# A change to a kernel

A Trainium2 kernel in raw Bass. Each change is traced through the code before it is run; then its result is given, and at the end why.

## The inputs

From the reference program:

~~~python
D_MODEL = 1024
BATCH = 1
SEQ = 512
DEPTH = 2
N_MIXERS = 2
HEAD_DIM = 128
N_MAIN_HEADS = 12
N_MEM_HEADS = 4
N_MEM = 256
INNER = (N_MAIN_HEADS + N_MEM_HEADS) * HEAD_DIM
MAIN_W = N_MAIN_HEADS * HEAD_DIM
MEM_W = N_MEM_HEADS * HEAD_DIM
RET_KEY_DIM = HEAD_DIM // 2
BLOCK_Q = 128
RET_CHUNK = 128
ROPE_BASE = 10000.0
EPS = 1e-6
NEG = -1e30
FOX_IN = 3 * MAIN_W + N_MAIN_HEADS + MEM_W + INNER
RET_IN = 2 * N_MAIN_HEADS * RET_KEY_DIM + MAIN_W + MEM_W + INNER
N_FOX = len(range(0, DEPTH, N_MIXERS))
N_RET = len(range(1, DEPTH, N_MIXERS))
DEPTH_2 = 1
DILATED_PATTERNS = ((128, 1), (512, 4), (2048, 16))
N_GROUPS = len(DILATED_PATTERNS)
HEADS_PER_GROUP = 4
N_HEADS_A = N_GROUPS * HEADS_PER_GROUP
QKV_WIDTH = N_HEADS_A * HEAD_DIM
ATTN_OUT = HEADS_PER_GROUP * HEAD_DIM
CONV_DIM = D_MODEL
CONV_WIDTH = 31
D_FF = 2816
FFN_CONV_WIDTH = 3
N_BUCKETS = 32
MAX_DISTANCE = 2048
IN_WIDTH = 3 * QKV_WIDTH + 2 * CONV_DIM + 2 * D_MODEL
RMS_EPS = 1e-6
LN_EPS = 1e-5
def setup_inputs(seed=0):
    out = dict(first_inputs(seed))
    for name, value in second_inputs(seed + 1).items():
        if name != "x":
            out[name + "_2"] = value
    return out
def setup_inputs(seed=0):
    import zlib
    import numpy as np
    out = dict(_drawn_inputs(seed))
    spreads = {}
    factors = {'mem_norm_g': 8.0, 'b_gate_2': 8.0, 'conv_ln_b_2': 3.381, 'ffn_conv_b_2': 3.38}
    for name, (base, spread) in spreads.items():
        noise = np.random.default_rng([zlib.crc32(name.encode()), seed]).standard_normal(out[name].shape)
        drawn = base * np.exp(spread * noise) if base else spread * noise
        out[name] = __import__('jax').numpy.asarray(drawn.astype(out[name].dtype))
    for name, factor in factors.items():
        out[name] = (out[name] * factor).astype(out[name].dtype)
    return out
~~~

## The kernel

This version passes the check below. Parts that the changes do not touch are left out, as marked.

~~~python
from contextlib import ExitStack
from typing import NamedTuple
import concourse.bass as bass
import numpy as np
from concourse import mybir
F32 = mybir.dt.float32
F32R = mybir.dt.float32r
BF16 = mybir.dt.bfloat16
ALU = mybir.AluOpType
ACT = mybir.ActivationFunctionType
AX = mybir.AxisListType.X
P = 128
S = 512
D = 1024
KC = D // P
NT = S // P
NMEM = 256
MT = NMEM // P
HEADS = 12
# ... lines 20 to 31 left out
JOINED = 4
CONV = 31
FFC = 3
D_FF = 2816
FC = D_FF // P
REACH = 640
BUCKETS = 32
TAPS_GLU, TAPS_DIL = 12, 6
# ... lines 40 to 45 stand in the diff
    nb: int
# ... lines 47 to 54 stand in the diff
        return (self.G + k) % 2
def phases():
    out, B, G = {}, 0, 0
    for name, turns, nb, ng in (
        ("forget", 1, 1, 1), ("fox", HEADS, 4, 4), ("mem0", MEM_HEADS, 4, 4), ("wo0", KC // 2, 4, 2),
        ("ret", HEADS // 2, 6, 6), ("mem1", MEM_HEADS, 4, 4), ("wo1", KC // 2, 4, 2),
        ("glu", KC, 2, 2), ("dil", 1, 9 * JOINED, 9 * JOINED), ("mix", KC, 4, 4),
        ("out", KC // 2, 2, 2), ("up", FC, 2, 2), ("down", KC // 2, 6, 2)):
# ... lines 63 to 69 left out
def build(nc, t, out):
    PH, TOTAL = phases()
    order = list(PH)
    ctx = ExitStack()
    with ctx:
        def sb(name, shape, dt=F32, scope=ctx):
            return scope.enter_context(nc.sbuf_tensor(name, shape, dt))
        def pb(name):
            return ctx.enter_context(nc.psum_tensor(name, [P, 512], F32))
        def sem(name):
            return ctx.enter_context(nc.semaphore(name))
# ... lines 81 to 94 stand in the diff
        sq = sb("sq", [P, S])
# ... lines 96 to 101 left out
        with ExitStack() as begin:
            xin = sb("xin", [P, NT, D], F32, begin)
            memin = sb("memin", [P, MT, D], F32, begin)
            vrows = sb("vrows", [V_ROWS, P], F32, begin)
            dwrows = sb("dwrows", [CONV, D], F32, begin)
# ... lines 107 to 113 stand in the diff
            Oh = sb("Oh", [P, INNER // P, S], F32R, one)
# ... lines 115 to 136 left out
        with ExitStack() as two:
# ... lines 138 to 160 left out
            with ExitStack() as mix:
                Gh = sb("Gh", [P, KC, S], F32R, mix)
                Gl = sb("Gl", [P, KC, S], F32R, mix)
                ya = sb("ya", [P, S], F32, mix)
                mixed = sb("mixed", [P, S], F32, mix)
        with ExitStack() as three:
            Y = sb("Y", [P, KC, S], F32, three)
            with ExitStack() as ending:
# ... lines 169 to 176 stand in the diff
            gw = sb("gw", [P, S], F32, three)
            ff = sb("ff", [P, S], F32, three)
        proj = [pb(f"proj{i}") for i in range(2)]
        A = [pb(f"A{i}") for i in range(4)]
        PV = pb("PV")
# ... lines 182 to 184 left out
        b_dram = nc.dram_tensor("bias_scratch", (HEADS, GROUPS * REACH), F32, kind="Internal").ap()
# ... lines 186 to 192 stand in the diff
        evac = sem("evac")
        in_x, in_mem, in_vec, in_const = sem("in_x"), sem("in_mem"), sem("in_vec"), sem("in_const")
        in_rope, in_bucket, in_c, in_btab = sem("in_rope"), sem("in_bucket"), sem("in_c"), sem("in_btab")
        in_decay = [sem(f"in_decay{e}") for e in range(2)]
        act_turn, sp_turn = sem("act_turn"), sem("sp_turn")
        c_stored, b_stored = sem("c_stored"), sem("b_stored")
        dve_own, act_own = sem("dve_own"), sem("act_own")
        consts, rb_set = sem("consts"), sem("rb_set")
        turned0 = sem("turned0")
        taken0 = sem("taken0")
        mem_sq, mem_rms, mem_scaled, mem_turned, mem_hi, mem_lo = (sem(x) for x in ("mem_sq", "mem_rms", "mem_scaled", "mem_turned", "mem_hi", "mem_lo"))
        b_made, b_out, o_last = sem("b_made"), sem("b_out"), sem("o_last")
        h_hi, h_ready = sem("h_hi"), sem("h_ready")
        sq_ready, sq2_ready, acc_done = sem("sq_ready"), sem("sq2_ready"), sem("acc_done")
        stats, rms_ready, sq2_scaled = sem("stats"), sem("rms_ready"), sem("sq2_scaled")
        f_step, f_act, c_ready = sem("f_step"), sem("f_act"), sem("c_ready")
        scores, maxed, exped, normed = sem("scores"), sem("maxed"), sem("exped"), sem("normed")
        turned, probs_out, pv_done, o_done = sem("turned"), sem("probs_out"), sem("pv_done"), sem("o_done")
        v_turned, v_out, z_tanh, gated = sem("v_turned"), sem("v_out"), sem("z_tanh"), sem("gated")
        r_scores, r_decayed, r_pv, r_ob, r_ms, r_rms, r_out = (sem(x) for x in ("r_scores", "r_decayed", "r_pv", "r_ob", "r_ms", "r_rms", "r_out"))
# ... lines 213 to 216 left out
        d_scores, d_maxed, d_exped, d_normed, d_turned, d_out, d_pv = (sem(x) for x in ("d_scores", "d_maxed", "d_exped", "d_normed", "d_turned", "d_out", "d_pv"))
# ... lines 218 to 224 left out
        def since(eng, s, value):
            if not isinstance(value, int) or value > 0:
                eng.wait_ge(s, value)
        def apart(eng, counter):
            eng.sem_inc(counter, 1)
        class Own:
# ... lines 231 to 237 left out
            def turns(self, first, last, per, i):
                self.start = self.base + self.k
                self.base, self.k, self.per = self.start + (i - first) * per, 0, per
                self.end = self.start + (last - first) * per
# ... lines 242 to 254 left out
        def source(name, i, b):
            if name == "forget":
                return w_fox, 3 * MAIN_W, 0, 8
            if name == "fox":
                return w_fox, i * P + [0, MAIN_W, 2 * MAIN_W, Z_FOX][b], 0, 8
            if name in ("mem0", "mem1"):
                L = int(name[-1])
                main, qm, zz = ((w_fox, QM_FOX, Z_FOX), (w_ret, QM_RET, Z_RET))[L]
                return ((main, i * P + qm, 0, 8), (w_kv[L], i * P, 0, 8), (w_kv[L], i * P + MEM_W, 0, 8),
                        (main, i * P + (zz + MAIN_W), 0, 8))[b]
            if name in ("wo0", "wo1"):
                return w_o[int(name[-1])], i * (2 * P) + (b % 2) * P, 8 * (b // 2), 8
            if name == "ret":
                col = i * (2 * P) + [Z_RET, Z_RET + P, V_RET, V_RET + P][b] if b < 4 else i * P + (b - 4) * HEADS * DK
                return w_ret, col, 0, 8
            if name == "glu":
                return w_win, i * P + (GLU0 + b * D), 0, 8
            if name == "dil":
                j, (g, c) = b // 9, divmod(b % 9, 3)
                return w_win, c * QKV + (g * JOINED + j) * P, 0, 8
            if name == "mix":
                return ((w_win, i * P + GATES0, 0, 8), (w_win, i * P + (GATES0 + D), 0, 8), (w_pw, i * P, 0, 8),
                        (w_ao, i * P, 0, 4))[b]
            if name == "out":
                return w_o2, i * (2 * P) + b * P, 0, 8
            if name == "up":
                return w_up, i * P + b * D_FF, 0, 8
            if name == "down":
                return w_dn, i * (2 * P) + (b // 3) * P, 8 * (b % 3), (8, 8, 6)[b % 3]
# ... lines 284 to 297 stand in the diff
            for i in range(NT):
                sp.dma_start(xin[:, i, :], t["x"][0, i * P:(i + 1) * P, :]).then_inc(in_x, 16)
            load("forget", 0, 0)
            for name in order[1:]:
                if TURNS[name] == 1:
# ... lines 303 to 315 stand in the diff
                    sp.wait_ge(o_dve, x - 3)
                else:
                    sp.wait_ge(o_act, x + 1 if x < 4 else x - 1)
                sp.dma_start(out[0, i * P:(i + 1) * P, h * S:(h + 1) * S],
                             otile[:, i, h * S:(h + 1) * S]).then_inc(stored, 16)
# ... lines 321 to 333 stand in the diff
            for c in range(FFC):
                pool.dma_start(ffrows[:, c, :], t["ffn_conv_w_2"][0, c].rearrange("(a p) -> a p", p=P)).then_inc(in_bucket, 16)
            pool.dma_start(ffrows[:, 3, :], t["ffn_conv_b_2"][0].rearrange("(a p) -> a p", p=P)).then_inc(in_bucket, 16)
            pool.memset(rb[:], 1.0).then_inc(rb_set, 1)
# ... lines 338 to 346 stand in the diff
            pool.dma_start(rcos[:], t["c_cos"]).then_inc(in_rope, 16)
            pool.dma_start(rsin[:], t["c_sin"]).then_inc(in_rope, 16)
            def fox_turn(i):
# ... lines 350 to 357 left out
                else:
                    pool.wait_ge(scores, 4 * i)
                    row = c_dram[:, bass.ds(i, 1), :].rearrange("a b n -> a (b n)")
# ... lines 361 to 375 stand in the diff
                for g in range(GROUPS):
                    w = 256 if g == 0 else S
# ... lines 378 to 432 stand in the diff
                own.settle()
                f(dst[:], src[:], ACT.Exp, scale=-0.5).then_inc(rms_ready, 1)
            for x, row, rows in (("norm_g", V_NORM, 16), ("final_norm_g", V_FINAL, 8), ("mem_norm_g", V_MEM, 8),
# ... lines 436 to 440 left out
                v = v.rearrange("a n -> (a n)") if len(v.shape) == 2 else v
# ... lines 442 to 450 stand in the diff
# ... lines 451 to 519 left out
            def ret_square(r):
# ... lines 521 to 523 left out
                f(osq, PV[:], ACT.Square).then_inc(r_ob, 1)
# ... lines 525 to 530 left out
            def ret_swap(i, b):
                ph = PH["ret"]
                act.wait_ge(w_used, ph.n(i, b) + 1)
                src = proj[ph.bank(b)]
                for a in range(4):
                    ins = f(swapped[32 * a:32 * a + 32, :], src[32 * (a ^ 1):32 * (a ^ 1) + 32, :], ACT.Copy)
                ins.then_inc(r_swap, 1)
# ... lines 538 to 562 stand in the diff
                    since(act, r_table, i * 2 + e)
                    f(ztanh[:], z[e][:], ACT.Tanh, scale=0.5).then_inc(r_tanh, 1)
            def wo_step(name, i, kk):
# ... lines 566 to 575 left out
                act.wait_ge(evac, ph.g(i, kk) + 1)
# ... lines 577 to 602 left out
# ... lines 603 to 613 stand in the diff
            with act.Fori(1, MEM_HEADS) as i:
                softmax_turn("mem1", i, i + u, "mem")
# ... lines 616 to 620 left out
# ... lines 621 to 633 stand in the diff
# ... lines 634 to 642 left out
            def d_result(h):
                act.wait_ge(d_pv, NT * (h + 1))
                f(Ah[:, h, :], PV[:], ACT.Copy).then_inc(d_hi, 1)
            def d_vtok(h, g):
                act.wait_ge(d_vturned, GROUPS * h + g + 1)
                f(dv[h % 2][g][:].rearrange("p a b -> p (a b)"), VT[:], ACT.Copy).then_inc(d_v, 1)
# ... lines 649 to 697 left out
            last = JOINED - 1
# ... lines 699 to 718 left out
            def post_square(name, c, k, gi):
                act.wait_ge(evac, gi + 1)
                act.wait_ge(acc_done, k)
# ... lines 722 to 731 stand in the diff
                f(Hh[:, c, :], X[:, c, :], ACT.Identity, scale=vec[:, V_FPRE + c:V_FPRE + c + 1]).then_inc(h_hi, 1)
                since(act, x_sq_used, c - 1)
# ... lines 734 to 738 left out
            def up_last(i):
# ... lines 740 to 742 left out
# ... lines 743 to 752 stand in the diff
                    apart(act, act_turn)
# ... lines 754 to 772 stand in the diff
                act.wait_ge(o_turned, x + 1)
                f(otile[:, i, h * S:(h + 1) * S], piece[x][:], ACT.Copy).then_inc(o_act, 1)
        @block.vector
        def _(dve):
            own = Own(dve, dve_own)
            tt, ts, stt = dve.tensor_tensor, dve.tensor_scalar, dve.scalar_tensor_tensor
            def ch(x, c):
# ... lines 780 to 785 stand in the diff
# ... lines 786 to 790 left out
            ts(vec[:, V_HALFGATE:V_HALFGATE + 16], vec[:, V_BGATE:V_BGATE + 16], 0.5, None, ALU.mult).then_inc(taken0, 1)
            for step in range(KC + 1):
# ... lines 793 to 796 left out
                if step:
                    c = step - 1
                    dve.wait_ge(h_hi, c + 1)
                    stt(Hl[:, c, :], X[:, c, :], vec[:, V_NORM + c:V_NORM + c + 1], Hh[:, c, :].bitcast(F32),
                        ALU.mult, ALU.subtract).then_inc(h_ready, 1)
            dve.wait_ge(rms_ready, 1)
# ... lines 803 to 825 left out
            tt(f_a, f_x, f_a, ALU.subtract).then_inc(f_step, 1)
# ... lines 827 to 829 left out
# ... lines 830 to 836 stand in the diff
# ... lines 837 to 840 left out
                ts(negmax, tops, -1.0, None, ALU.mult).then_inc(maxed, 1)
# ... lines 842 to 923 left out
            def ret_turn(i, before):
                ph = PH["ret"]
                for b in range(2):
                    arrived("ret", i, b)
                    since(dve, r_table, i * 2 + (b - 1))
                    tt(z[b][:], proj[ph.bank(b)][:], rms[:], ALU.mult).then_inc(evac, 1)
                    if b == 0 and before:
                        ret_decay(i * 2 - 2, 0, i - 1)
                arrived("ret", i, 2)
                tt(vT[:], proj[ph.bank(2)][:], rms[:], ALU.mult).then_inc(evac, 1)
                if before:
                    ret_decay(i * 2 - 1, 1, i - 1)
                if before:
                    ret_out(i * 2 - 2, 0)
                arrived("ret", i, 3)
                dve.wait_ge(r_vturned, i * 2 + 1)
                tt(vT[:], proj[ph.bank(3)][:], rms[:], ALU.mult).then_inc(evac, 1)
                if before:
                    ret_out(i * 2 - 1, 1)
                rope(i, 4, q)
                rope(i, 5, k)
                for e in range(2):
                    dve.wait_ge(r_tanh, i * 2 + (e + 1))
                    stt(gate[e][:], ztanh[:], 1.0, z[e][:], ALU.add, ALU.mult).then_inc(r_table, 1)
# ... lines 948 to 995 left out
            dve.wait_ge(rms_ready, 2)
# ... lines 997 to 999 left out
# ... lines 1000 to 1008 stand in the diff
            with dve.Fori(1, MEM_HEADS) as i:
                own.turns(1, MEM_HEADS, 4, i)
# ... lines 1011 to 1017 left out
            dve.wait_ge(rms_ready, 3)
# ... lines 1019 to 1021 left out
            dve.wait_ge(rms_ready, 4)
# ... lines 1023 to 1041 left out
            conv = convolution()
# ... lines 1043 to 1056 stand in the diff
                own.settle()
                stt(cin[:, c, CONV - 1:], ctanh, 1.0, cval, ALU.add, ALU.mult).then_inc(g_in, 1)
                dve.wait_ge(g_in, c + 1)
            def d_soft(h, i):
# ... lines 1061 to 1072 left out
                ts(negmax[:, 0:1], rinv[:, 1:2], -1.0, None, ALU.mult).then_inc(d_maxed, 1)
# ... lines 1074 to 1082 left out
            def layer_norm(b):
# ... lines 1084 to 1095 left out
                if 6 <= b:
                    for c in (2 * b - 12, 2 * b - 11):
                        dve.wait_ge(l_hi, c + 1)
                        stt(Cl[:, c, :], C[:, c, :], 0.5, Ch[:, c, :].bitcast(F32), ALU.mult, ALU.subtract).then_inc(l_lo, 1)
            ph = PH["dil"]
            for h in range(JOINED):
                for b in range(9):
                    g, c = divmod(b, 3)
                    nb = 9 * h + b
                    arrived("dil", 0, nb)
                    src = proj[ph.bank(nb)][:]
                    if c == 0:
                        stt(dq[h % 2][g][:], src, SCALE, rms[:], ALU.mult, ALU.mult).then_inc(evac, 1)
                    elif c == 1:
                        tt(dk[h % 2][g][:, ::-1], src, rms[:], ALU.mult).then_inc(evac, 1)
# ... lines 1111 to 1116 stand in the diff
                    if h < JOINED - 1:
# ... lines 1118 to 1128 left out
            def mix_gate(i, b):
                arrived("mix", i, b)
                tt(mg[:], proj[PH["mix"].bank(b)][:], rms[:], ALU.mult).then_inc(evac, 1)
# ... lines 1132 to 1146 left out
            last = JOINED - 1
# ... lines 1148 to 1204 left out
            dve.wait_ge(rms_ready, 6)
# ... lines 1206 to 1208 left out
            def up_last(i, part):
# ... lines 1210 to 1217 left out
                    stt(ff[:], cg[:], 0.5, cv[:], ALU.mult, ALU.mult).then_inc(u_f, 1)
# ... lines 1219 to 1230 stand in the diff
                    dve.wait_ge(u_conv0, i * 2 + (b + 1))
                    own.mark(stt(dst[:], src[:, 1:1 + S], taps_of(i, 1, b), dst[:], ALU.mult, ALU.add))
                    own.settle()
                    ins = stt(dst[:], src[:, 0:S], taps_of(i, 0, b), dst[:], ALU.mult, ALU.add)
                    if b == 0:
# ... lines 1236 to 1246 stand in the diff
            own.mark(dve.memset(acc[:], 0.0))
            own.settle()
            def down_turn(i):
                for b in range(6):
                    if b % 3 == 2:
                        kk = b // 3
# ... lines 1253 to 1261 stand in the diff
                    c = step
# ... lines 1263 to 1269 left out
                dve.tensor_copy(otile[:, i, S:2 * S], piece[NT + i][:]).then_inc(o_dve, 1)
# ... lines 1271 to 1279 stand in the diff
                dst = proj[ph.bank(kk)][:, 0:n]
                ah, al, base = acts
                for c in range(chunks):
                    if each:
                        each(c)
                    xh, xl = ah[:, base + c, 0:n], al[:, base + c, 0:n]
                    mm(dst, whi[s][:, c, :], xh, start=(first and c == 0), stop=False)
                    mm(dst, whi[s][:, c, :], xl, start=False, stop=False)
                    ins = mm(dst, wlo[s][:, c, :], xh, start=False, stop=(last and c == chunks - 1))
                ins.then_inc(w_used, 1)
            H = (Hh, Hl, 0)
# ... lines 1291 to 1293 left out
            pe.transpose(PV[:, 0:V_ROWS], vrows[:], ident[0:V_ROWS, 0:V_ROWS]).then_inc(turned0, 1)
# ... lines 1295 to 1414 left out
            def ret_values(r, e):
                pe.wait_ge(r_decayed, r + 1)
# ... lines 1417 to 1426 left out
            def ret_turn_values(i, e):
                pe.wait_ge(evac, PH["ret"].g(i, 2 + e) + 1)
                since(pe, r_v, i * 2 + e)
# ... lines 1430 to 1460 stand in the diff
                    if u and b == 0:
# ... lines 1462 to 1469 left out
            def statistics(k, bank=VT, source=acc):
                pe.wait_ge(acc_done, k)
                mm(bank[:], mean_d[:], source[:], start=True, stop=True).then_inc(stats, 1)
# ... lines 1473 to 1481 left out
            with pe.Fori(1, KC // 2) as i:
                wo_turn("wo0", i, 0)
# ... lines 1484 to 1493 stand in the diff
            with pe.Fori(1, MEM_HEADS) as i:
                softmax_turn("mem1", i, i + u, "mem")
# ... lines 1496 to 1501 left out
            products("glu", 0, 0, 0, H, each=lambda c: pe.wait_ge(h_ready, 2 * KC + c + 1))
            statistics(2 * KC)
# ... lines 1504 to 1512 stand in the diff
                since(pe, d_out, NT * h + i)
# ... lines 1514 to 1582 left out
            pe.wait_ge(d_lo, JOINED)
            products("mix", 0, 3, 3, (Ah, Al, 0), chunks=JOINED)
            with pe.Fori(1, KC) as i:
                products("mix", i, 0, 0, H)
                products("mix", i, 1, 1, H)
                products("mix", i, 2, 2, (Ch, Cl, 0))
# ... lines 1589 to 1597 stand in the diff
                    pe.wait_ge(rms_ready, 5)
# ... lines 1599 to 1601 left out
# ... lines 1602 to 1619 stand in the diff
# ... lines 1620 to 1653 left out
# ... lines 1654 to 1660 stand in the diff
# ... lines 1661 to 1665 left out
~~~

## The check

Each version is built for the chip and then run in the instruction-level simulator with its race detector on. The run must end, and the outputs must be finite and agree with the reference within bounds. A version can fail by a data race, a semaphore race, a deadlock, NaN or inf, wrong values, a read of memory that it has not written, or a refusal by the build. The simulator fills memory that was never written with NaN and refuses most reads of bytes that still belong to an earlier tile.

## Change 1, to the kernel above

~~~diff
--- before.py
+++ after.py
@@ -40,6 +40,8 @@
 TRI = [0, 512, 896, 1152]
 GELU_C = 0.7978845608028654
 GELU_A = 0.044715
+RING = 4
+HI_AHEAD, LO_AHEAD = 3, 2
 class Phase(NamedTuple):
     B: int
     G: int
@@ -47,8 +49,10 @@
     ng: int
     def n(self, i, b):
         return i * self.nb + (self.B + b)
-    def slot(self, b):
-        return (self.B + b) % 2
+    def place(self, par, b):
+        return par * self.nb + self.B + b
+    def slot(self, par, b):
+        return self.place(par, b) % RING
     def g(self, i, k):
         return i * self.ng + (self.G + k)
     def bank(self, k):
@@ -81,14 +85,15 @@
         X = sb("X", [P, KC, S])
         Hh = sb("Hh", [P, KC, S], F32R)
         Hl = sb("Hl", [P, KC, S], F32R)
-        wraw = [sb(f"wraw{s}", [P, KC, P]) for s in range(2)]
-        whi = [sb(f"whi{s}", [P, KC, P], F32R) for s in range(2)]
-        wlo = [sb(f"wlo{s}", [P, KC, P], F32R) for s in range(2)]
+        whi = [sb(f"whi{s}", [P, KC, P], F32R) for s in range(RING)]
+        with ExitStack() as landing:
+            wraw = [sb(f"wraw{s}", [P, KC, P], F32, landing) for s in range(RING)]
+        wlo = [sb(f"wlo{s}", [P, KC, P], F32R) for s in range(RING)]
         ident = sb("ident", [P, P])
         identb = sb("identb", [P, P], BF16)
         mean_d = sb("mean_d", [P, P])
         vec = sb("vec", [P, V_COLS])
-        dwT = sb("dwT", [P, KC * CONV])
+        dwT = sb("dwT", [P, KC * CONV + 8])
         ffT = sb("ffT", [P, 4 * 2 * FC])
         rms = sb("rms", [P, S])
         acc = sb("acc", [P, S])
@@ -107,7 +112,7 @@
             ffrows = sb("ffrows", [2 * FC, 4, P], F32, begin)
             memsq = sb("memsq", [P, D], F32, begin)
             squared = sb("squared", [P, S], F32, begin)
-            rb = sb("rb", [BUCKETS + 1, HEADS], F32, begin)
+            rb = sb("rb", [BUCKETS + 1, HEADS + 4], F32, begin)[:, 0:HEADS]
             hot = sb("hot", [BUCKETS + 1, GROUPS * REACH], F32, begin)
             bias_rows = sb("bias_rows", [HEADS, GROUPS * REACH], F32, begin)
         with ExitStack() as one:
@@ -169,8 +174,8 @@
                 otile = sb("otile", [P, NT, D], F32, ending)
             Fh = sb("Fh", [P, FC, S], F32R, three)
             Fl = sb("Fl", [P, FC, S], F32R, three)
-            ug = sb("ug", [P, S + FFC - 1], F32, three)
-            uv = sb("uv", [P, S + FFC - 1], F32, three)
+            ug = sb("ug", [P, S + 16], F32, three)
+            uv = sb("uv", [P, S + 16], F32, three)
             cg = sb("cg", [P, S], F32, three)
             cv = sb("cv", [P, S], F32, three)
             gs = sb("gs", [P, S], F32, three)
@@ -186,7 +191,7 @@
         def bias_ap(g, j):
             return bass.AP(b_dram.tensor, (g * JOINED + j) * GROUPS * REACH + g * REACH,
                            [[1, P], [1, 256 if g == 0 else S]])
-        w_landed = [sem(f"w_landed{s}") for s in range(2)]
+        w_landed = [sem(f"w_landed{s}") for s in range(RING)]
         w_hi = sem("w_hi")
         w_lo = sem("w_lo")
         w_used = sem("w_used")
@@ -284,14 +289,22 @@
         TURNS = {"forget": 1, "fox": HEADS, "mem0": MEM_HEADS, "wo0": KC // 2, "ret": HEADS // 2,
                  "mem1": MEM_HEADS, "wo1": KC // 2, "glu": KC, "dil": 1, "mix": KC, "out": KC // 2,
                  "up": FC, "down": KC // 2}
+        def rows_of(name, i, b, ahead):
+            n = PH[name].n(i, b) + ahead
+            if isinstance(n, int):
+                of = next(x for x in reversed(order) if PH[x].B <= n)
+                return source(of, *divmod(n - PH[of].B, PH[of].nb))[3]
+            return 4 if name == "mix" and b + ahead == 3 else 8
+        def pairs(name):
+            return 1 if PH[name].nb % RING == 0 else 2
         block = ctx.enter_context(nc.Block())
         @block.sync
         def _(sp):
-            def load(name, i, b):
+            def load(name, i, b, par=0):
                 ph = PH[name]
-                n, s = ph.n(i, b), ph.slot(b)
+                n, s = ph.n(i, b), ph.slot(par, b)
                 w, col, row, rows = source(name, i, b)
-                since(sp, w_lo, n - 1)
+                since(sp, w_used, n - (RING - 1))
                 apart(sp, sp_turn)
                 sp.dma_start(wraw[s][:, 0:rows, :], w[:, row:row + rows, bass.ds(col, P)]).then_inc(w_landed[s], 16)
             sp.dma_start(ident[:], t["c_ident"]).then_inc(in_const, 16)
@@ -303,13 +316,18 @@
                     for b in range(PH[name].nb):
                         load(name, 0, b)
                     continue
-                first = 1 if name == "fox" else 0
-                if first:
+                if name == "fox":
                     for b in range(4):
                         load(name, 0, b)
-                with sp.Fori(first, TURNS[name]) as i:
-                    for b in range(PH[name].nb):
-                        load(name, i, b)
+                    with sp.Fori(1, TURNS[name]) as i:
+                        for b in range(4):
+                            load(name, i, b)
+                    continue
+                pars = pairs(name)
+                with sp.Fori(0, TURNS[name] // pars) as h:
+                    for par in range(pars):
+                        for b in range(PH[name].nb):
+                            load(name, h * pars + par, b, par)
             for x in (0, 1, 2, 3, 4, 6, 5, 7):
                 h, i = divmod(x, NT)
                 if x in (4, 5):
@@ -321,13 +339,14 @@
             sp.wait_ge(stored, 16 * 2 * NT)
         @block.gpsimd
         def _(pool):
-            def split(name, i, b):
+            def split(name, i, b, par=0):
                 ph = PH[name]
-                n, s = ph.n(i, b), ph.slot(b)
-                if isinstance(n, int) and n + 2 >= TOTAL:
+                n, s = ph.n(i, b) + LO_AHEAD, (ph.place(par, b) + LO_AHEAD) % RING
+                if isinstance(n, int) and n >= TOTAL:
                     return
-                pool.wait_ge(w_hi, n + 3)
-                pool.tensor_tensor(wlo[s][:], wraw[s][:], whi[s][:].bitcast(F32), ALU.subtract).then_inc(w_lo, 1)
+                r = rows_of(name, i, b, LO_AHEAD)
+                pool.wait_ge(w_hi, n + 1)
+                pool.tensor_tensor(wlo[s][:, 0:r, :], wraw[s][:, 0:r, :], whi[s][:, 0:r, :].bitcast(F32), ALU.subtract).then_inc(w_lo, 1)
             pool.wait_ge(in_x, 16 * NT)
             pool.dma_start(memin[:], t["mem"][0].rearrange("(a p) n -> p a n", p=P)).then_inc(in_mem, 16)
             pool.dma_start(dwrows[:], t["conv_dw_w_2"][0]).then_inc(in_bucket, 16)
@@ -338,9 +357,9 @@
             pool.wait_ge(rb_set, 1)
             pool.dma_start(rb[0:BUCKETS, :], t["rel_bias_2"]).then_inc(in_bucket, 16)
             pool.dma_start(hot[:], t["c_bucket"]).then_inc(in_bucket, 16)
-            for n in range(2):
+            for n in range(LO_AHEAD):
                 pool.wait_ge(w_hi, n + 1)
-                pool.tensor_tensor(wlo[n % 2][:], wraw[n % 2][:], whi[n % 2][:].bitcast(F32), ALU.subtract).then_inc(w_lo, 1)
+                pool.tensor_tensor(wlo[n][:], wraw[n][:], whi[n][:].bitcast(F32), ALU.subtract).then_inc(w_lo, 1)
             split("forget", 0, 0)
             pool.wait_ge(b_out, 4)
             pool.dma_start(b_dram, bias_rows[:]).then_inc(b_stored, 16)
@@ -361,15 +380,13 @@
                 pool.dma_start(crow[:], row).then_inc(in_c, 16)
                 split("fox", i, 2)
                 split("fox", i, 3)
-            def ret_turn(i):
-                first = isinstance(i, int)
+            def ret_turn(i, par):
                 for b in range(6):
-                    split("ret", i, b)
+                    split("ret", i, b, par)
                     if b in (3, 5):
                         e = b // 5
-                        if not first:
-                            pool.wait_ge(r_decayed, 2 * i + (e - 1))
-                        src = t["c_decay"][e] if first else t["c_decay"][bass.ds(2 * i + e, 1)].rearrange("a p n -> (a p) n")
+                        since(pool, r_decayed, 2 * i + (e - 1))
+                        src = t["c_decay"][2 * i + e] if isinstance(i, int) else t["c_decay"][bass.ds(2 * i + e, 1)].rearrange("a p n -> (a p) n")
                         pool.dma_start(decay[e][:], src).then_inc(in_decay[e], 16)
             def biases(j):
                 at = 0
@@ -378,55 +395,53 @@
                     pool.dma_start(btab[:, at:at + w], bias_ap(g, j)).then_inc(in_btab, 16)
                     at += w
             def turns(name):
-                with pool.Fori(0, TURNS[name]) as i:
-                    for b in range(PH[name].nb):
-                        split(name, i, b)
+                if name == "mix":
+                    pool.wait_ge(w_lo, PH[name].B + LO_AHEAD)
+                pars = pairs(name)
+                with pool.Fori(0, TURNS[name] // pars) as h:
+                    for par in range(pars):
+                        for b in range(PH[name].nb):
+                            split(name, h * pars + par, b, par)
             fox_turn(0)
             with pool.Fori(1, HEADS) as i:
                 fox_turn(i)
             turns("mem0")
             turns("wo0")
-            ret_turn(0)
-            with pool.Fori(1, HEADS // 2) as i:
-                ret_turn(i)
-            for name in ("mem1", "wo1", "glu"):
+            ret_turn(0, 0)
+            ret_turn(1, 1)
+            with pool.Fori(1, HEADS // 4) as h:
+                for par in range(2):
+                    ret_turn(h * 2 + par, par)
+            for name in ("mem1", "wo1"):
                 turns(name)
             pool.wait_ge(b_stored, 16)
-            for h in range(JOINED):
-                for b in range(9):
-                    split("dil", 0, 9 * h + b)
-                    if h == 0 and b == 0:
-                        pool.wait_ge(rms_ready, 4)
-                        biases(0)
-                    if h and b == 7:
-                        pool.wait_ge(d_maxed, NT * h)
-                        biases(h)
-            for name in ("mix", "out", "up"):
+            pool.wait_ge(rms_ready, 4)
+            biases(0)
+            for h in range(1, JOINED):
+                pool.wait_ge(d_maxed, NT * h)
+                biases(h)
+            for name in ("mix", "out"):
                 turns(name)
-            with pool.Fori(0, TURNS["down"] - 1) as i:
+            pool.wait_ge(w_lo, PH["down"].B + LO_AHEAD)
+            for i in range(TURNS["down"]):
                 for b in range(6):
-                    split("down", i, b)
-            for b in range(6):
-                split("down", TURNS["down"] - 1, b)
+                    split("down", i, b, i % 2)
         @block.scalar
         def _(act):
             own = Own(act, act_own)
             f = act.activation
-            def split(name, i, b):
+            def split(name, i, b, par=0):
                 ph = PH[name]
-                n, s = ph.n(i, b), ph.slot(b)
-                if isinstance(n, int) and n + 2 >= TOTAL:
+                n, n0 = ph.n(i, b) + HI_AHEAD, ph.place(par, b) + HI_AHEAD
+                if isinstance(n, int) and n >= TOTAL:
                     return
-                m = n + 2
-                act.wait_ge(w_landed[s], landed(ph, i, b))
-                act.wait_ge(w_used, n + 1)
-                f(whi[s][:], wraw[s][:], ACT.Copy).then_inc(w_hi, 1)
-            def landed(ph, i, b):
-                n0 = ph.B + b + 2
-                if isinstance(i, int):
-                    return 16 * ((ph.n(i, b) + 2) // 2 + 1)
-                assert ph.nb % 2 == 0
-                return i * (8 * ph.nb) + 16 * (n0 // 2 + 1)
+                s = n0 % RING
+                act.wait_ge(w_landed[s], landed(ph, i, n0, par))
+                r = rows_of(name, i, b, HI_AHEAD)
+                since(act, w_used, n - (RING - 1))
+                f(whi[s][:, 0:r, :], wraw[s][:, 0:r, :], ACT.Copy).then_inc(w_hi, 1)
+            def landed(ph, i, n0, par):
+                return (i - par) * (16 * ph.nb // RING) + 16 * (n0 // RING + 1)
             def rms_of(src, dst, k, ready=stats):
                 act.wait_ge(ready, k)
                 own.mark(f(src[:], src[:], ACT.Ln, bias=EPS))
@@ -442,9 +457,9 @@
                 act.dma_start(vrows[row:row + rows, :], v.rearrange("(a p) -> a p", p=P)).then_inc(in_vec, 16)
             act.dma_start(forget_b, t["fox_b_f"].rearrange("a h -> h a")).then_inc(in_vec, 16)
             act.dma_start(maskf, t["c_mask"]).then_inc(in_const, 16)
-            for n in range(2):
-                act.wait_ge(w_landed[n % 2], 16)
-                f(whi[n % 2][:], wraw[n % 2][:], ACT.Copy).then_inc(w_hi, 1)
+            for n in range(HI_AHEAD):
+                act.wait_ge(w_landed[n], 16)
+                f(whi[n][:], wraw[n][:], ACT.Copy).then_inc(w_hi, 1)
             act.wait_ge(in_const, 32)
             f(identb[:], ident[:], ACT.Copy)
             f(maskb[:], maskf, ACT.Copy).then_inc(consts, 1)
@@ -538,25 +553,25 @@
             def ret_vtok(r, e):
                 act.wait_ge(r_vturned, r + 1)
                 f(vtok[e][:].rearrange("p a b -> p (a b)"), VT[:], ACT.Copy).then_inc(r_v, 1)
-            def ret_turn(i, before):
-                split("ret", i, 0)
-                split("ret", i, 1)
+            def ret_turn(i, before, par):
+                split("ret", i, 0, par)
+                split("ret", i, 1, par)
                 if before:
                     ret_square(i * 2 - 2)
-                split("ret", i, 2)
+                split("ret", i, 2, par)
                 if before:
                     ret_rms(i * 2 - 2, VT)
-                split("ret", i, 3)
+                split("ret", i, 3, par)
                 ret_vtok(i * 2, 0)
                 if before:
                     ret_square(i * 2 - 1)
-                split("ret", i, 4)
+                split("ret", i, 4, par)
                 ret_vtok(i * 2 + 1, 1)
                 if before:
                     ret_rms(i * 2 - 1, A[3])
                 since(act, r_roped, i * 2)
                 ret_swap(i, 4)
-                split("ret", i, 5)
+                split("ret", i, 5, par)
                 act.wait_ge(r_roped, i * 2 + 1)
                 ret_swap(i, 5)
                 for e in range(2):
@@ -603,11 +618,12 @@
             with act.Fori(1, KC // 2) as i:
                 wo_turn("wo0", i, 0)
             rms_of(VT, rms, 1)
-            ret_turn(0, False)
-            ret_turn(1, True)
-            with act.Fori(2, HEADS // 2) as i:
-                own.turns(2, HEADS // 2, 2, i)
-                ret_turn(i, True)
+            ret_turn(0, False, 0)
+            ret_turn(1, True, 1)
+            with act.Fori(1, HEADS // 4) as h:
+                own.turns(1, HEADS // 4, 4, h)
+                for par in range(2):
+                    ret_turn(h * 2 + par, True, par)
             own.after()
             u = HEADS + MEM_HEADS
             softmax_turn("mem1", 0, u, "ret")
@@ -621,13 +637,14 @@
             own.settle()
             f(rms1[:], VT[:], ACT.Exp, scale=-0.5).then_inc(rms_ready, 1)
             rms_of(VT, rms, 3)
-            def glu_turn(i):
-                split("glu", i, 0)
-                split("glu", i, 1)
+            def glu_turn(i, par):
+                split("glu", i, 0, par)
+                split("glu", i, 1, par)
                 act.wait_ge(evac, PH["glu"].g(i, 1) + 1)
                 f(ctanh, cgate, ACT.Tanh, scale=0.5).then_inc(g_tanh, 1)
-            with act.Fori(0, KC) as i:
-                glu_turn(i)
+            with act.Fori(0, KC // 2) as h:
+                for par in range(2):
+                    glu_turn(h * 2 + par, par)
             def d_exp(h, i):
                 w = 2 * P * (i + 1) + (P if i == 0 else 2 * P)
                 act.wait_ge(d_maxed, NT * h + i + 1)
@@ -722,10 +739,12 @@
                 apart(act, act_turn)
                 yc_ = Y[:, c, :] if isinstance(c, int) else Y[:, bass.ds(c, 1), :].rearrange("p a n -> p (a n)")
                 f(sq[:], yc_, ACT.Square).then_inc(sq_ready, 1)
-            with act.Fori(0, KC // 2) as i:
-                for b in range(2):
-                    split("out", i, b)
-                    post_square("out", i * 2 + b, i * 2 + (2 * KC + b), PH["out"].g(i, b))
+            with act.Fori(0, KC // 4) as h:
+                for par in range(2):
+                    i = h * 2 + par
+                    for b in range(2):
+                        split("out", i, b, par)
+                        post_square("out", i * 2 + b, i * 2 + (2 * KC + b), PH["out"].g(i, b))
             rms_of(VT, rms, 4)
             for c in range(KC):
                 act.wait_ge(x_done, KC + c + 1)
@@ -743,10 +762,10 @@
                 apart(act, act_turn)
                 f(Fh[:, i, :] if isinstance(i, int) else Fh[:, bass.ds(i, 1), :].rearrange("p a n -> p (a n)"),
                   ff[:], ACT.Copy).then_inc(u_hi, 1)
-            def up_turn(i, before):
+            def up_turn(i, before, par):
                 ph = PH["up"]
                 for b, (src, dst) in enumerate(((ug, cg), (uv, cv))):
-                    split("up", i, b)
+                    split("up", i, b, par)
                     if before and b == 0:
                         up_last(i - 1)
                     act.wait_ge(evac, ph.g(i, b) + 1)
@@ -754,19 +773,22 @@
                     f(dst[:], src[:, FFC - 1:FFC - 1 + S], ACT.Identity, scale=taps_of(i, 2, b), bias=taps_of(i, 3, b)).then_inc(u_conv0, 1)
                 act.wait_ge(u_gate, i + 1)
                 f(gs[:], cg[:], ACT.Square).then_inc(u_sq, 1)
-            up_turn(0, False)
-            with act.Fori(1, FC) as i:
-                up_turn(i, True)
+            up_turn(0, False, 0)
+            up_turn(1, True, 1)
+            with act.Fori(1, FC // 2 - 1) as h:
+                for par in range(2):
+                    up_turn(h * 2 + par, True, par)
+            up_turn(FC - 2, True, 0)
+            up_turn(FC - 1, True, 1)
             up_last(FC - 1)
             def down_turn(i):
                 for b in range(6):
-                    split("down", i, b)
+                    split("down", i, b, i % 2)
                     if b % 3 == 2:
                         kk = b // 3
                         post_square("down", i * 2 + kk, i * 2 + (3 * KC + kk), PH["down"].g(i, kk))
-            with act.Fori(0, KC // 2 - 1) as i:
+            for i in range(KC // 2):
                 down_turn(i)
-            down_turn(KC // 2 - 1)
             rms_of(VT, rms, 5)
             for x in (0, 1, 2, 3, 6, 7):
                 h, i = divmod(x, NT)
@@ -780,6 +802,12 @@
                 return x[:, c, :] if isinstance(c, int) else x[:, bass.ds(c, 1), :].rearrange("p a n -> p (a n)")
             def arrived(name, i, b):
                 dve.wait_ge(w_used, PH[name].n(i, b) + 1)
+            def split(name, i, b, par=0):
+                ph = PH[name]
+                n, s = ph.n(i, b) + LO_AHEAD, (ph.place(par, b) + LO_AHEAD) % RING
+                r = rows_of(name, i, b, LO_AHEAD)
+                dve.wait_ge(w_hi, n + 1)
+                tt(wlo[s][:, 0:r, :], wraw[s][:, 0:r, :], whi[s][:, 0:r, :].bitcast(F32), ALU.subtract).then_inc(w_lo, 1)
             dve.memset(mean_d[:], 1.0 / D)
             own.mark(dve.memset(acc[:], 1.0))
             own.settle()
@@ -830,7 +858,7 @@
             dve.wait_ge(b_stored, 16)
             stt(c_lo, f_b, -1.0, c_hi.bitcast(F32), ALU.mult, ALU.subtract).then_inc(c_ready, 1)
             dve.wait_ge(turned0, 2 + KC)
-            ts(dwT[:], PV[:, 0:KC * CONV], 0.5, None, ALU.mult)
+            ts(dwT[:, 0:KC * CONV], PV[:, 0:KC * CONV], 0.5, None, ALU.mult)
             dve.tensor_copy(ffT[:], PV[:, 256:256 + 8 * FC]).then_inc(taken0, 1)
             def softmax(u, widths, at):
                 for i in range(NT):
@@ -1000,9 +1028,10 @@
             own.settle()
             ret_turn(0, False)
             ret_turn(1, True)
-            with dve.Fori(2, HEADS // 2) as i:
-                own.turns(2, HEADS // 2, 8, i)
-                ret_turn(i, True)
+            with dve.Fori(1, HEADS // 4) as h:
+                own.turns(1, HEADS // 4, 16, h)
+                for par in range(2):
+                    ret_turn(h * 2 + par, True)
             own.after()
             u = HEADS + MEM_HEADS
             softmax_turn("mem1", 0, u, "ret", 0)
@@ -1043,14 +1072,17 @@
             def taps(n):
                 for _ in range(n):
                     next(conv, None)
+            dve.wait_ge(w_lo, PH["glu"].B + LO_AHEAD)
             for c in range(KC):
                 ph = PH["glu"]
                 arrived("glu", c, 0)
                 tt(cval, proj[ph.bank(0)][:], rms[:], ALU.mult).then_inc(evac, 1)
+                split("glu", c, 0, c % 2)
                 if c:
                     taps(TAPS_GLU // 2)
                 arrived("glu", c, 1)
                 tt(cgate, proj[ph.bank(1)][:], rms[:], ALU.mult).then_inc(evac, 1)
+                split("glu", c, 1, c % 2)
                 if c:
                     taps(TAPS_GLU // 2)
                 dve.wait_ge(g_tanh, c + 1)
@@ -1111,6 +1143,7 @@
                     else:
                         since(dve, d_vturned, GROUPS * h + g)
                         tt(dvT[:, ::-1], src, rms[:], ALU.mult).then_inc(evac, 1)
+                    split("dil", 0, nb)
                     busy = h and b % 2 == 0 and b < 8
                     if busy:
                         d_soft(h - 1, b // 2)
@@ -1219,12 +1252,13 @@
                 else:
                     dve.wait_ge(u_hi, i + 1)
                     tt(ch(Fl, i), ff[:], ch(Fh, i).bitcast(F32), ALU.subtract).then_inc(u_lo, 1)
-            def up_turn(i, before):
+            def up_turn(i, before, par):
                 ph = PH["up"]
                 own.settle()
                 for b, (src, dst) in enumerate(((ug, cg), (uv, cv))):
                     arrived("up", i, b)
                     tt(src[:, FFC - 1:FFC - 1 + S], proj[ph.bank(b)][:], rms[:], ALU.mult).then_inc(evac, 1)
+                    split("up", i, b, par)
                     if before:
                         up_last(i - 1, b)
                 for b, (src, dst) in enumerate(((ug, cg), (uv, cv))):
@@ -1236,11 +1270,16 @@
                         ins.then_inc(u_gate, 1)
                     else:
                         own.mark(ins)
-            up_turn(0, False)
-            with dve.Fori(1, FC) as i:
-                own.turns(1, FC, 5, i)
-                up_turn(i, True)
+            dve.wait_ge(w_lo, PH["up"].B + LO_AHEAD)
+            up_turn(0, False, 0)
+            up_turn(1, True, 1)
+            with dve.Fori(1, FC // 2 - 1) as h:
+                own.turns(1, FC // 2 - 1, 10, h)
+                for par in range(2):
+                    up_turn(h * 2 + par, True, par)
             own.after()
+            up_turn(FC - 2, True, 0)
+            up_turn(FC - 1, True, 1)
             up_last(FC - 1, 0)
             up_last(FC - 1, 1)
             dve.wait_ge(stats, 4)
@@ -1253,9 +1292,8 @@
                         arrived("down", i, b)
                         dve.tensor_copy(ch(Y, i * 2 + kk), proj[PH["down"].bank(kk)][:]).then_inc(evac, 1)
                         add_square(i * 2 + (3 * KC + kk + 1))
-            with dve.Fori(0, KC // 2 - 1) as i:
+            for i in range(KC // 2):
                 down_turn(i)
-            down_turn(KC // 2 - 1)
             dve.wait_ge(rms_ready, 7)
             for step in range(KC + 1):
                 if step < KC:
@@ -1271,9 +1309,9 @@
         @block.tensor
         def _(pe):
             mm = pe.matmul
-            def products(name, i, b, kk, acts, n=S, first=True, last=True, chunks=KC, each=None):
+            def products(name, i, b, kk, acts, n=S, first=True, last=True, chunks=KC, each=None, par=0):
                 ph = PH[name]
-                s = ph.slot(b)
+                s = ph.slot(par, b)
                 if first:
                     since(pe, evac, ph.g(i, kk) - 1)
                 pe.wait_ge(w_lo, ph.n(i, b) + 1)
@@ -1430,31 +1468,31 @@
                 for j in range(NT):
                     ins = pe.transpose(VT[:, j * P:(j + 1) * P], vT[:, j * P:(j + 1) * P], ident[:])
                 ins.then_inc(r_vturned, 1)
-            def ret_turn(i, before):
+            def ret_turn(i, before, par):
                 if before:
-                    products("ret", i, 0, 0, H)
+                    products("ret", i, 0, 0, H, par=par)
                 else:
-                    products("ret", i, 0, 0, H, each=lambda c: pe.wait_ge(h_ready, KC + c + 1))
+                    products("ret", i, 0, 0, H, par=par, each=lambda c: pe.wait_ge(h_ready, KC + c + 1))
                     statistics(KC)
                 if before:
                     ret_scores(i * 2 - 2, 0, i - 1)
-                products("ret", i, 1, 1, H)
+                products("ret", i, 1, 1, H, par=par)
                 if before:
                     ret_values(i * 2 - 2, 0)
-                products("ret", i, 2, 2, H)
+                products("ret", i, 2, 2, H, par=par)
                 if before:
                     ret_mean(i * 2 - 2, VT)
                     ret_scores(i * 2 - 1, 1, i - 1)
-                products("ret", i, 3, 3, H)
+                products("ret", i, 3, 3, H, par=par)
                 if before:
                     ret_values(i * 2 - 1, 1)
                     pe.wait_ge(r_rms, i * 2 - 1)
                 ret_turn_values(i, 0)
-                products("ret", i, 4, 4, H)
+                products("ret", i, 4, 4, H, par=par)
                 if before:
                     ret_mean(i * 2 - 1, A[3])
                 ret_turn_values(i, 1)
-                products("ret", i, 5, 5, H)
+                products("ret", i, 5, 5, H, par=par)
             def wo_turn(name, i, u):
                 for b in range(2):
                     products(name, i, b, b, (Oh, Ol, 0), last=False)
@@ -1484,10 +1522,11 @@
             pe.wait_ge(v_out, HEADS + MEM_HEADS)
             pe.wait_ge(probs_out, HEADS + MEM_HEADS)
             pe.wait_ge(o_done, HEADS + MEM_HEADS)
-            ret_turn(0, False)
-            ret_turn(1, True)
-            with pe.Fori(2, HEADS // 2) as i:
-                ret_turn(i, True)
+            ret_turn(0, False, 0)
+            ret_turn(1, True, 1)
+            with pe.Fori(1, HEADS // 4) as h:
+                for par in range(2):
+                    ret_turn(h * 2 + par, True, par)
             u = HEADS + MEM_HEADS
             softmax_turn("mem1", 0, u, "ret")
             pe.wait_ge(r_rms, HEADS)
@@ -1504,9 +1543,12 @@
             products("glu", 0, 1, 1, H)
             pe.wait_ge(sq2_scaled, 1)
             statistics(2 * KC, VT, acc2)
-            with pe.Fori(1, KC) as i:
-                for b in range(2):
-                    products("glu", i, b, b, H)
+            for b in range(2):
+                products("glu", 1, b, b, H, par=1)
+            with pe.Fori(1, KC // 2) as h:
+                for par in range(2):
+                    for b in range(2):
+                        products("glu", h * 2 + par, b, b, H, par=par)
             def d_score(h, i):
                 a = h % 2
                 since(pe, evac, PH["dil"].g(0, 9 * h + 7) + 1)
@@ -1589,9 +1631,12 @@
                 products("mix", i, 3, 3, (Ah, Al, 0), chunks=JOINED)
             products("out", 0, 0, 0, (Gh, Gl, 0), each=lambda c: pe.wait_ge(m_lo, c + 1))
             products("out", 0, 1, 1, (Gh, Gl, 0))
-            with pe.Fori(1, KC // 2) as i:
-                for b in range(2):
-                    products("out", i, b, b, (Gh, Gl, 0))
+            for b in range(2):
+                products("out", 1, b, b, (Gh, Gl, 0), par=1)
+            with pe.Fori(1, KC // 4) as h:
+                for par in range(2):
+                    for b in range(2):
+                        products("out", h * 2 + par, b, b, (Gh, Gl, 0), par=par)
             statistics(3 * KC)
             def square_and_split(c):
                 if c == 0:
@@ -1602,18 +1647,20 @@
                 pe.wait_ge(h_ready, 3 * KC + c + 1)
             products("up", 0, 0, 0, H, each=square_and_split)
             products("up", 0, 1, 1, H)
-            with pe.Fori(1, FC) as i:
-                for b in range(2):
-                    products("up", i, b, b, H)
+            for b in range(2):
+                products("up", 1, b, b, H, par=1)
+            with pe.Fori(1, FC // 2) as h:
+                for par in range(2):
+                    for b in range(2):
+                        products("up", h * 2 + par, b, b, H, par=par)
             def down_turn(i):
                 for b in range(6):
                     kk, x = divmod(b, 3)
                     if b < 3:
                         pe.wait_ge(u_lo, min(8 * (x + 1), FC))
-                    products("down", i, b, kk, (Fh, Fl, 8 * x), first=(x == 0), last=(x == 2), chunks=(8, 8, 6)[x])
-            with pe.Fori(0, KC // 2 - 1) as i:
+                    products("down", i, b, kk, (Fh, Fl, 8 * x), first=(x == 0), last=(x == 2), chunks=(8, 8, 6)[x], par=i % 2)
+            for i in range(KC // 2):
                 down_turn(i)
-            down_turn(KC // 2 - 1)
             statistics(4 * KC)
             for x in range(2 * NT):
                 h, i = divmod(x, NT)
@@ -1654,7 +1701,7 @@
 def kernel(**inputs):
     import concourse.bacc as bacc
     from concourse.bass_utils import run_bass_kernel_spmd
-    nc = bacc.Bacc("TRN2", target_bir_lowering=False, num_devices=1)
+    nc = bacc.Bacc("TRN2", target_bir_lowering=False, num_devices=1, dynamic_dma_scratch_size=8192)
     arrays, t = {}, {}
     for name, a in [(n, inputs[n]) for n in _INS] + list(tables().items()):
         arrays[name] = np.ascontiguousarray(a)
~~~

### Trace

**Step 1. Hunks in order.**
- Constants `RING = 4`, `HI_AHEAD, LO_AHEAD = 3, 2`; `Phase.place` is new and `slot(par, b)` becomes mod 4.
- `whi`, `wlo` and `wraw` get four buffers; `wraw` is allocated in a scope `landing` that closes before `wlo` is allocated.
- `dwT`, `ug`, `uv`, `rb` are padded.
- `w_landed` has four semaphores; `rows_of` and `pairs` are new.
- sync: `load` waits on `w_used` instead of `w_lo`; loops are paired.
- gpsimd: `split` produces lo of n+2; glu, dil and up splits leave it; biases move; `w_lo` handover waits appear.
- scalar: `split` makes hi of n+3; ret, glu, out, up are paired, down unrolled.
- vector: new `split`, used in glu, dil, up; `own.turns` counts change.
- tensor: `par` passed to `products`; loops regrouped.
- `dynamic_dma_scratch_size=8192`.

**Step 2. Does `wlo` lie on `wraw`?** `whi` takes 4 x 4096 bytes per partition, then `wraw` takes 16384 bytes and is released, then `wlo` asks for the same four sizes. With stack allocation `wlo[s]` has the address of `wraw[s]`. The subtraction `tt(wlo[s].., wraw[s].., whi[s]..)` is then in place, element on element. Both inputs and the output have identical order and size, so no element is overwritten before it is read, as no shift exists.

**Step 3. Life of one slot.** Take n=7, slot 3. Load waits `w_used >= 4`: products 0 to 3 are done, so `wlo[3]` and `whi[3]` of n=3 are free. Scalar waits `w_landed[3]`, then `w_used >= 4`, then writes `whi[3]` and increments `w_hi` to 8. Lo waits `w_hi >= 8`, so the scalar read of `wraw[3]` is complete before its bytes change. The product waits `w_lo >= 8`. Every reader is covered, and one DMA at a time is in flight per `w_landed`.

**Step 4. Landed values.** `(i - par) * (16*nb//RING) + 16*(n0//RING + 1)`. Bases are forget 0, fox 1, mem0 49, wo0 65, ret 81, mem1 117, wo1 133, glu 149, dil 165, mix 201, out 233, up 241, down 285, total 309. For ret i=3, par=1, b=2: n = 101, target 104, slot 0, true value 16*27=432. Formula: n0 = 6+81+2+3=92, 2*24 + 16*24 = 432. For up i=19, par 1, b=1: target 241+39+3=283, slot 3, value 16*71=1136; n0=2+241+1+3=247, 18*8+16*62=1136. Down i=3, b=0: target 306, value 16*77=1232; n0=6+285+3=294, 48+16*74=1232. They agree.

**Step 5. Loop coverage.** ret: 0, 1, then h=1..2 gives 2..5. glu: tensor 0, 1, h=1..3 gives 2..7. out: 0, 1, then 2, 3. up: tensor 0, 1, 2..21; scalar and vector 0, 1, h=1..9 gives 2..19, then 20, 21. Phases with nb 4 or 36 need no parity, because nb divides by 4. `own.turns` doubles 8 to 16, 2 to 4 and 5 to 10 while trips halve; the `own` body is left out, but the calls match its printed `start`, `per` and `end`.

**Step 6. Are short blocks read where nothing landed?** Mix b=3 has 4 rows. Scalar hi at b=0 has b+3=3, lo at b=1 has b+2=3, both give 4; the tensor engine uses `chunks=JOINED`. Down's third blocks have 6 rows: up turn 21, b=1 on scalar targets 288 (down b=2), and the turn is static, so `rows_of` finds 6. Down itself is static everywhere. The last loop trips that cross phases reach only 8-row blocks, for example glu into dil, mix into out, out into up. Scalar and gpsimd return at n >= 309; the vector engine never gets there.

**Step 7. Two engines increment `w_lo`. Can a wait be met by the wrong one?** gpsimd through wo1 ends at n=148, lo 150, count 151; vector waits 149+2=151. Vector dil ends with lo 202, count 203; gpsimd waits 203. gpsimd out ends at count 243; vector waits 243. Vector up ends at 287; gpsimd waits 287. Each handover is ordered and exact.

**Step 8. Deadlock?** Vector `split` of block n needs `w_hi >= n+3`, that is scalar's split of n-1, which needs products through n-2 and load n+2, itself waiting `w_used >= n-1`. In up, scalar issues split(i,0) before waiting evac(i,0); vector after evac(i,1) needs only that one. In glu, the first vector split needs hi 151, from wo1's last scalar split. In dil, the scalar loop is left out; vector at nb needs scalar's split nb-1, and vector's softmax piece of nb comes after, so scalar must not place that split behind work of step nb. The visible structure gives one block of slack. At start, load n=4 waits for product 0, which of the ring needs lo 0 and hi 0 to 2 only.

**Step 9. The scalar wait fell from `w_used >= n+1` to `>= n`. Did something lean on it?** `ret_vtok` overwrites `vtok[0]`, read by `ret_values(i*2-2, 0)`. It waits `r_vturned >= 2i+1`, whose transposes are issued after both value products. The Trainium skill's TensorE page says matmuls complete in program order, so this closes. `ret_swap` has its own `w_used` wait, `glu_turn` waits evac, whose vector instruction follows the previous `cin` write. `post_square` waits evac and `acc_done`. The fox and dil scalar bodies are left out; they stay open.

**Step 10. DMAs moved on gpsimd.** `biases(0)` used to follow dil's first split and now waits `b_stored` and `rms_ready >= 4`. Scalar's fourth increment comes after wo1 and both glu statistics, so earlier-phase memory is finished. The layout of `btab` is left out; an overlay with glu temporaries would be open. Later `biases(h)` wait `d_maxed >= 4h`, as before. Decay DMAs keep `r_decayed` at 2i+e-1: for i=1, 1 and 2; for i=0 skipped.

**Step 11. Space and operands.** Weights go from 24576 to 32768 bytes, +8192; the scratch named by the constructor drops to 8192 from the 16 KiB in the skill's SBUF page, which offsets it apart from pads of 32, 56 and 56 bytes. The full total is left out. `rb` is now a slice, and `rb[:]`, `rb[0:BUCKETS, :]` still name 12 columns. `dwT` is written as `[:, 0:KC*CONV]`, matching PV. All split operands are SBUF and start at partition 0, so the quadrant hang does not apply. The Trainium skill puts descriptor overflow of the SBUF carveout on the Pool queue; the printed DMAs there have at most a few hundred runs each, none element-wise.

**Step 12. Weighing.** No printed line yields a fault. The riskiest new access is the DMA into `wraw[s]` over `wlo[s]`, closed by `since(sp, w_used, n - (RING - 1))`. What remains is a hidden dependence on the weaker scalar wait, a scope overlay under `btab`, or tight space. The forecast is a pass.

Verdict before the run: it passes the check (chance of passing: 79 in 100).

### Result

The version passed the check. It also gave the right result on a Trainium2 chip.

## Why change 1 passed

A near version read memory that it had not written, or went out of bounds:

~~~text
RuntimeError: Attempt to read data for sbuf tensor wraw0 (id: 13) accessed memory that's potentially conflicting with
  - wlo0 (line 80, 
~~~

From that version to this one (the hunks that bear on the fault; 2 others are left out):

~~~diff
--- before.py
+++ after.py
@@ -290,4 +290,10 @@
                  "mem1": MEM_HEADS, "wo1": KC // 2, "glu": KC, "dil": 1, "mix": KC, "out": KC // 2,
                  "up": FC, "down": KC // 2}
+        def rows_of(name, i, b, ahead):
+            n = PH[name].n(i, b) + ahead
+            if isinstance(n, int):
+                of = next(x for x in reversed(order) if PH[x].B <= n)
+                return source(of, *divmod(n - PH[of].B, PH[of].nb))[3]
+            return 4 if name == "mix" and b + ahead == 3 else 8
         def pairs(name):
             return 1 if PH[name].nb % RING == 0 else 2
@@ -339,6 +345,7 @@
                 if isinstance(n, int) and n >= TOTAL:
                     return
+                r = rows_of(name, i, b, LO_AHEAD)
                 pool.wait_ge(w_hi, n + 1)
-                pool.tensor_tensor(wlo[s][:], wraw[s][:], whi[s][:].bitcast(F32), ALU.subtract).then_inc(w_lo, 1)
+                pool.tensor_tensor(wlo[s][:, 0:r, :], wraw[s][:, 0:r, :], whi[s][:, 0:r, :].bitcast(F32), ALU.subtract).then_inc(w_lo, 1)
             pool.wait_ge(in_x, 16 * NT)
             pool.dma_start(memin[:], t["mem"][0].rearrange("(a p) n -> p a n", p=P)).then_inc(in_mem, 16)
@@ -431,6 +438,7 @@
                 s = n0 % RING
                 act.wait_ge(w_landed[s], landed(ph, i, n0, par))
+                r = rows_of(name, i, b, HI_AHEAD)
                 since(act, w_used, n - (RING - 1))
-                f(whi[s][:], wraw[s][:], ACT.Copy).then_inc(w_hi, 1)
+                f(whi[s][:, 0:r, :], wraw[s][:, 0:r, :], ACT.Copy).then_inc(w_hi, 1)
             def landed(ph, i, n0, par):
                 return (i - par) * (16 * ph.nb // RING) + 16 * (n0 // RING + 1)
@@ -768,7 +776,9 @@
             up_turn(0, False, 0)
             up_turn(1, True, 1)
-            with act.Fori(1, FC // 2) as h:
+            with act.Fori(1, FC // 2 - 1) as h:
                 for par in range(2):
                     up_turn(h * 2 + par, True, par)
+            up_turn(FC - 2, True, 0)
+            up_turn(FC - 1, True, 1)
             up_last(FC - 1)
             def down_turn(i):
~~~

`wraw` is allocated inside `landing`, which closes before `wlo` is allocated, so `wlo[s]` reuses the bytes of `wraw[s]`. A load fills only `wraw[s][:, 0:rows, :]`. The easiest break is a short block, because its remaining rows still belong to the old `wlo[s]`.

The first short block is mix b=3 of turn 0: n = 201+3 = 204, slot 204 % 4 = 0, 4 rows. The near version copied all of `wraw[s][:]`, and its message names `wraw0` against `wlo0`. That pair fits this block. The likely first reader is the scalar copy in `split` at mix b=0, because the lo subtraction waits for `w_hi`; the message printed does not name the instruction.

The present version reads `wraw[s][:, 0:r, :]` in both the scalar and gpsimd splits. `rows_of` gives 4 where `name == "mix" and b + ahead == 3`, and looks up static blocks in `source`.

Down's third block is 285+2 = 287. Scalar reaches it from up turn 21, b=1 (284+3), which is why `up_turn(FC - 1, True, 1)` is static: a register index would return 8 rows instead of 6.

The rule comes from the simulator's message and the code. On the bytes that are shared, `since(sp, w_used, n - (RING - 1))` orders the new load after the last product.

The trace in hindsight. Step 6 decided it, with step 2 supplying the shared bytes. Step 6 is false in two places. The first is "up turn 21, b=1 on scalar targets 288 (down b=2)". The block is 241+42+1+3 = 287, and down b=2 is 285+2 = 287; the conclusion of 6 rows stands. The second is "Down itself is static everywhere": sync still loads down in `sp.Fori(0, TURNS[name] // pars)`, which is harmless because the rows in `source` depend only on b there. Step 5 is false in "trips halve" for up: the old loop ran 21 trips, the new one runs 9, with turns 1, 20 and 21 static. Step 11's list of pads omits the 16 bytes added to `rb`. Step 12 ranked the DMA over `wlo[s]` as riskiest, while the near run broke on the row bound. Steps 5, 8, 9, 10 and 11 left doubts on unprinted lines (the `Own` body, the scalar dil loop, fox, `btab`, the space total); the pass settles these for the check, and the chip gave the right result.

To carry over. When a landing buffer is made to share bytes with the result computed from it, check that every read of it covers only the rows that the latest load wrote, including short blocks reached by look-ahead across a phase boundary from a register-indexed loop.
